# A change to a kernel

A Trainium2 kernel in Tile. Each change is traced through the code before it is run; then its result is given, and at the end why.

## The reference

~~~python
import jax, jax.numpy as jnp
from jax import lax
import numpy as np
D_MODEL = 1024
BATCH = 1
SEQ = 2048
DEPTH = 1
CHUNK = 64
Q_BLOCK = 128
EPS = 1e-6
SB_HEADS = 8
SB_HEAD_DIM = 64
SB_WIDTH = SB_HEADS * SB_HEAD_DIM
MLA_HEADS = 8
MLA_NOPE_DIM = 64
MLA_ROPE_DIM = 32
MLA_V_DIM = 64
MLA_Q_LORA = 384
MLA_KV_LORA = 256
MLA_QK_DIM = MLA_NOPE_DIM + MLA_ROPE_DIM
MLA_WIDTH = MLA_HEADS * MLA_V_DIM
ROPE_THETA = 10000.0
N_BRANCH = 2
IN_SPLIT_SIZES = (SB_WIDTH, SB_WIDTH, SB_WIDTH, SB_WIDTH,
                  MLA_Q_LORA, MLA_KV_LORA, MLA_ROPE_DIM, MLA_WIDTH,
                  N_BRANCH * D_MODEL)
IN_COLS = sum(IN_SPLIT_SIZES)
kernel_name = "hybrid_stickbreaking_mla_gated_block"
def rmsnorm(x, g):
    x32 = x.astype(jnp.float32)
    inv = lax.rsqrt(jnp.mean(x32 * x32, axis=-1, keepdims=True) + EPS)
    return (x32 * inv).astype(x.dtype) * g
def rope_tables(seq_len):
    half = MLA_ROPE_DIM // 2
    inv_freq = ROPE_THETA ** (-jnp.arange(half, dtype=jnp.float32) / half)
    ang = jnp.arange(seq_len, dtype=jnp.float32)[:, None] * inv_freq[None, :]
    return jnp.cos(ang), jnp.sin(ang)
def apply_rope(x, cos, sin):
    half = x.shape[-1] // 2
    x32 = x.astype(jnp.float32)
    x1, x2 = x32[..., :half], x32[..., half:]
    c, s = cos[None, :, None, :], sin[None, :, None, :]
    return jnp.concatenate([x1 * c - x2 * s, x1 * s + x2 * c], axis=-1).astype(x.dtype)
def to_query_blocks(q):
    b, s, h, d = q.shape
    return q.reshape(b, s // Q_BLOCK, Q_BLOCK, h, d).transpose(1, 0, 3, 2, 4)
def from_query_blocks(o):
    nb, b, h, qb, d = o.shape
    return o.transpose(1, 0, 3, 2, 4).reshape(b, nb * qb, h, d)
def stick_breaking_attention(q, k, v):
    seq_len = q.shape[1]
    scale = q.shape[-1] ** -0.5
    key_pos = jnp.arange(seq_len)
    qb = to_query_blocks(q)
    def block(args):
        q_blk, i = args
        q_pos = i * Q_BLOCK + jnp.arange(Q_BLOCK)
        z = jnp.einsum("bhqd,bshd->bhqs", q_blk, k).astype(jnp.float32) * scale
        strict = key_pos[None, :] < q_pos[:, None]
        log_beta = jax.nn.log_sigmoid(z)
        log_1m = jnp.where(strict, jax.nn.log_sigmoid(-z), 0.0)
        later = lax.cumsum(log_1m, axis=3, reverse=True) - log_1m
        w = jnp.where(strict, jnp.exp(log_beta + later), 0.0)
        return jnp.einsum("bhqs,bshd->bhqd", w.astype(v.dtype), v)
    o = lax.map(block, (qb, jnp.arange(qb.shape[0])))
    return from_query_blocks(o)
def chunk_causal_softmax_attention(q, k, v):
    seq_len = q.shape[1]
    scale = q.shape[-1] ** -0.5
    key_chunk = jnp.arange(seq_len) // CHUNK
    qb = to_query_blocks(q)
    def block(args):
        q_blk, i = args
        q_chunk = (i * Q_BLOCK + jnp.arange(Q_BLOCK)) // CHUNK
        allowed = key_chunk[None, :] <= q_chunk[:, None]
        z = jnp.einsum("bhqd,bshd->bhqs", q_blk, k).astype(jnp.float32) * scale
        p = jax.nn.softmax(jnp.where(allowed, z, -jnp.inf), axis=-1)
        return jnp.einsum("bhqs,bshd->bhqd", p.astype(v.dtype), v)
    o = lax.map(block, (qb, jnp.arange(qb.shape[0])))
    return from_query_blocks(o)
def setup_inputs(seed: int = 0) -> dict:
    key = jax.random.key(seed)
    ks = jax.random.split(key, 16)
    f32 = jnp.float32
    def nrm(k, shape, fan_in):
        return jax.random.normal(k, shape, f32) * (fan_in ** -0.5)
    def gain(k, n):
        return 1.0 + 0.01 * jax.random.normal(k, (DEPTH, n), f32)
    return {
        "x": jax.random.normal(ks[0], (BATCH, SEQ, D_MODEL), f32),
        "norm_in_g": gain(ks[1], D_MODEL),
        "w_in": nrm(ks[2], (DEPTH, D_MODEL, IN_COLS), D_MODEL),
        "b_gate": 0.1 * jax.random.normal(ks[3], (DEPTH, N_BRANCH * D_MODEL), f32),
        "q_norm_g": gain(ks[4], MLA_Q_LORA),
        "w_q_up": nrm(ks[5], (DEPTH, MLA_Q_LORA, MLA_HEADS * MLA_QK_DIM), MLA_Q_LORA),
        "kv_norm_g": gain(ks[6], MLA_KV_LORA),
        "w_kv_up": nrm(ks[7], (DEPTH, MLA_KV_LORA, MLA_HEADS * (MLA_NOPE_DIM + MLA_V_DIM)), MLA_KV_LORA),
        "w_o_sb": nrm(ks[8], (DEPTH, SB_WIDTH, D_MODEL), SB_WIDTH),
        "w_o_mla": nrm(ks[9], (DEPTH, MLA_WIDTH, D_MODEL), MLA_WIDTH),
        "w_out": nrm(ks[10], (DEPTH, D_MODEL, D_MODEL), D_MODEL),
        "norm_f_g": 1.0 + 0.01 * jax.random.normal(ks[11], (D_MODEL,), f32),
    }
def reference(x, norm_in_g, w_in, b_gate, q_norm_g, w_q_up, kv_norm_g, w_kv_up,
              w_o_sb, w_o_mla, w_out, norm_f_g):
    b, s, _ = x.shape
    cos, sin = rope_tables(s)
    offsets = [int(o) for o in np.cumsum(IN_SPLIT_SIZES)[:-1]]
    for l in range(DEPTH):
        h = rmsnorm(x, norm_in_g[l])
        proj = jnp.einsum("bsd,de->bse", h, w_in[l])
        (q_sb, k_sb, v_sb, gate_sb, c_q, c_kv, k_rope,
         gate_mla, gate_logits) = jnp.split(proj, offsets, axis=-1)
        o_sb = stick_breaking_attention(
            q_sb.reshape(b, s, SB_HEADS, SB_HEAD_DIM),
            k_sb.reshape(b, s, SB_HEADS, SB_HEAD_DIM),
            v_sb.reshape(b, s, SB_HEADS, SB_HEAD_DIM)).reshape(b, s, SB_WIDTH)
        y_sb = jnp.einsum("bsc,cd->bsd", o_sb * jax.nn.silu(gate_sb), w_o_sb[l])
        q = jnp.einsum("bsr,re->bse", rmsnorm(c_q, q_norm_g[l]), w_q_up[l])
        q = q.reshape(b, s, MLA_HEADS, MLA_QK_DIM)
        q_nope, q_rope = q[..., :MLA_NOPE_DIM], q[..., MLA_NOPE_DIM:]
        q_rope = apply_rope(q_rope, cos, sin)
        kv = jnp.einsum("bsr,re->bse", rmsnorm(c_kv, kv_norm_g[l]), w_kv_up[l])
        kv = kv.reshape(b, s, MLA_HEADS, MLA_NOPE_DIM + MLA_V_DIM)
        k_nope, v_mla = kv[..., :MLA_NOPE_DIM], kv[..., MLA_NOPE_DIM:]
        k_rope = apply_rope(k_rope[:, :, None, :], cos, sin)
        q_full = jnp.concatenate([q_nope, q_rope], axis=-1)
        k_full = jnp.concatenate(
            [k_nope, jnp.broadcast_to(k_rope, (b, s, MLA_HEADS, MLA_ROPE_DIM))], axis=-1)
        o_mla = chunk_causal_softmax_attention(q_full, k_full, v_mla).reshape(b, s, MLA_WIDTH)
        y_mla = jnp.einsum("bsc,cd->bsd", o_mla * jax.nn.silu(gate_mla), w_o_mla[l])
        g = jax.nn.sigmoid(gate_logits + b_gate[l]).reshape(b, s, N_BRANCH, D_MODEL)
        merged = g[:, :, 0, :] * y_sb + g[:, :, 1, :] * y_mla
        x = x + jnp.einsum("bsd,de->bse", merged, w_out[l])
    return rmsnorm(x, norm_f_g)
_drawn_inputs = setup_inputs
def setup_inputs(seed=0):
    import zlib
    import numpy as np
    out = dict(_drawn_inputs(seed))
    spreads = {}
    factors = {'norm_in_g': 8.0, 'b_gate': 7.292, 'q_norm_g': 8.0, 'kv_norm_g': 8.0, 'norm_f_g': 5.653}
    for name, (base, spread) in spreads.items():
        noise = np.random.default_rng([zlib.crc32(name.encode()), seed]).standard_normal(out[name].shape)
        drawn = base * np.exp(spread * noise) if base else spread * noise
        out[name] = __import__('jax').numpy.asarray(drawn.astype(out[name].dtype))
    for name, factor in factors.items():
        out[name] = (out[name] * factor).astype(out[name].dtype)
    return out
~~~

## The kernel

This version passes the check below. Parts that the changes do not touch are left out, as marked.

~~~python
from contextlib import ExitStack
import numpy as np
import concourse.bass as bass
import concourse.tile as tile
from concourse import mybir
F32 = mybir.dt.float32
F16 = mybir.dt.float16
AF = mybir.ActivationFunctionType
ALU = mybir.AluOpType
AX = mybir.AxisListType
P = 128
S = 2048
D = 1024
NB = S // P
KD = D // P
H = 8
WB = 384
EPS = 1e-6
HS = 2.0 ** 10
WS = 2.0 ** 14
PS = 2.0 ** 14
QS = 2.0 ** -20
TINY = 1e-30
NEG = -3.0e38
PLAN = [17] * 8 + [8] * 7 + [4]
SCALES = ("g", 5)
EARLY = 4
LEAD = 7
FIRST = 0
def block_kernel(tc, x, norm_in_g, w_in, w_ck, b_gate, q_norm_g, w_q_up, kv_norm_g, w_kv_up,
                 w_o_sb, w_o_mla, w_out, norm_f_g, rope, out):
    nc = tc.nc
    V, A, G, T, SP = nc.vector, nc.scalar, nc.gpsimd, nc.tensor, nc.sync
    with ExitStack() as ctx:
        const = ctx.enter_context(tc.tile_pool(name="const", bufs=1))
        big = ctx.enter_context(tc.tile_pool(name="big", bufs=1))
        fctx = ctx.enter_context(ExitStack())
        wfp = fctx.enter_context(tc.tile_pool(name="wfp", bufs=2, side="right"))
        wctx = fctx.enter_context(ExitStack())
        wst = wctx.enter_context(tc.tile_pool(name="wst", bufs=2, side="right"))
        sm = ctx.enter_context(tc.tile_pool(name="sm", bufs=6))
        dram = ctx.enter_context(tc.tile_pool(name="dram", bufs=1, space=bass.MemoryType.DRAM))
        qk_d = [dram.tile([P, 4, NB, 128], F16, name=f"qkd{b}") for b in range(H // 2)]
        v_d = [dram.tile([P, 2, NB, 128], F16, name=f"vd{b}") for b in range(H // 2)]
        mq_d = [dram.tile([P, 4, NB, 2, 128], F16, name=f"mqd{g}") for g in range(2)]
        mk_d = dram.tile([P, NB, H + 1, 128], F16, name="mkd")
        mv_d = dram.tile([P, NB, H, 128], F16, name="mvd")
        o_d = dram.tile([P, NB, 1024], F32, name="od")
        g_d = [dram.tile([P, 3072], F32, name=f"gd{i}") for i in range(NB)]
        g_in = const.tile([P, KD], F32, name="g_in")
        g_q = const.tile([P, 3], F32, name="g_q")
        g_kv = const.tile([P, 2], F32, name="g_kv")
        rp = const.tile([P, NB, 64], F32, name="rp")
        mhalf = const.tile([P, 1], F32, name="mhalf")
# ... lines 55 to 58 left out
        def largest_square(g, n, name):
            a = const.tile([P, 1], F32, name=name)
            t = const.tile([P, n], F32, name=name + "t")
            V.tensor_tensor(out=t, in0=g, in1=g, op=ALU.mult)
            V.tensor_reduce(out=a, in_=t, axis=AX.X, op=ALU.max)
            return a
# ... lines 65 to 67 left out
        wjunk = const.tile([P, 1024], mybir.dt.bfloat16, name="wjunk")
        def inv_rms(ssq, c1, c0, f):
            V.tensor_scalar(out=f, in0=ssq, scalar1=c1, scalar2=c0, op0=ALU.mult, op1=ALU.add)
            G.tensor_tensor(out=f, in0=f, in1=mhalf, op=ALU.pow)
        def bound_of(ss, g2, m, rm):
            V.tensor_reduce(out=m, in_=ss, axis=AX.X, op=ALU.add)
            if g2 is not None:
                V.tensor_tensor(out=m, in0=m, in1=g2, op=ALU.mult)
            G.partition_all_reduce(m, m, P, bass.bass_isa.ReduceOp.max)
            V.tensor_scalar(out=m, in0=m, scalar1=TINY, scalar2=None, op0=ALU.max)
            G.tensor_tensor(out=rm, in0=m, in1=mhalf, op=ALU.pow)
            V.tensor_tensor(out=m, in0=m, in1=rm, op=ALU.mult)
        def weight_tiles(kk, n):
            t = wst.tile([P, 3072], F32, name="w", tag="w")
            return [t[:, 1536 * a:1536 * (a + 1)].bitcast(F16)[:, 0:kk * n].rearrange("p (k c) -> p k c", c=n) for a in range(2)]
        def prep_w(src, kk, n, g, g2, name):
            m = const.tile([P, 1], F32, name=f"m_{name}")
            am = sm.tile([P, KD], F32, name="am", tag="am")
            kh = 4 if kk == 8 else kk
            st = []
            for k0 in range(0, kk, kh):
                s = wfp.tile([P, 4 * WB], F32, name="wf", tag="wf")[:, 0:kh * n].rearrange("p (k c) -> p k c", c=n)
                SP.dma_start(out=s, in_=src[:, k0:k0 + kh, :])
                for k in range(0, kh, 2):
                    A.activation(out=wjunk[:, 0:2 * n], in_=s[:, k:k + 2, :].rearrange("p k c -> p (k c)"), func=AF.Square,
                                 accum_out=am[:, (k0 + k) // 2:(k0 + k) // 2 + 1])
                st.append(s)
            gs = sm.tile([P, KD], F32, name="gs", tag="gs")
            rm = sm.tile([P, 1], F32, name="rm", tag="rm")
            bound_of(am[:, 0:kk // 2], g2, m, rm)
            V.tensor_scalar(out=gs[:, 0:kk], in0=g, scalar1=rm, scalar2=WS, op0=ALU.mult, op1=ALU.mult)
            hi, lo = weight_tiles(kk, n)
            for k in range(kk):
                s = st[k // kh][:, k % kh, :]
                A.activation(out=hi[:, k, :], in_=s, func=AF.Copy, scale=gs[:, k:k + 1])
                V.scalar_tensor_tensor(out=lo[:, k, :], in0=s, scalar=gs[:, k:k + 1], in1=hi[:, k, :],
                                       op0=ALU.mult, op1=ALU.subtract)
            return hi, lo, m
        def split(src, scale, hi, lo):
            A.activation(out=hi, in_=src, func=AF.Copy, scale=scale)
            V.scalar_tensor_tensor(out=lo, in0=src, scalar=scale, in1=hi, op0=ALU.mult, op1=ALU.subtract)
        def gemm(ps, xh, xl, wh, wl, kk, first=True, last=True):
            for k in range(kk):
                T.matmul(out=ps, lhsT=xh(k), rhs=wh(k), start=(k == 0), stop=False)
                T.matmul(out=ps, lhsT=xh(k), rhs=wl(k), start=False, stop=False)
                T.matmul(out=ps, lhsT=xl(k), rhs=wh(k), start=False, stop=(k == kk - 1))
        tps = []
        with ExitStack() as tctx:
            actx = tctx.enter_context(ExitStack())
            pctx = tctx.enter_context(ExitStack())
            pmm = pctx.enter_context(tc.tile_pool(name="pmm", bufs=2, space=bass.MemoryType.PSUM, side="right"))
            psum = actx.enter_context(tc.tile_pool(name="psum", bufs=2, space=bass.MemoryType.PSUM))
            un = actx.enter_context(tc.tile_pool(name="un", bufs=3))
            kvp = actx.enter_context(tc.tile_pool(name="kvp", bufs=3))
            one = actx.enter_context(tc.tile_pool(name="one", bufs=1))
            rctx = wctx.enter_context(ExitStack())
            mctx = wctx.enter_context(ExitStack())
            rows = rctx.enter_context(tc.tile_pool(name="rows", bufs=2, side="right"))
            more = []
            count = [0]
            def ps_mm():
                return pmm.tile([P, 512], F32, name="mm", tag="mm")
            def ps_z():
                return psum.tile([P, 1024], F32, name="z", tag="z")
            def ps_av():
                return psum.tile([P, 512], F32, name="av", tag="av")
            hT = [big.tile([P, 2 * KD, S // 2], F16, name=f"hT{a}", tag=f"big{a}") for a in range(2)]
            junk = rows.tile([P, WB], mybir.dt.bfloat16, name="junk", bufs=1)
            def u_tile():
                return un.tile([P, 1032], F32, name="U", tag="U")
            def b_tile():
                return un.tile([P, 1032], F32, name="B", tag="B")
            def hl_tile(n):
                count[0] += 1
                pool, bufs = (more[0], 3) if more and count[0] % 5 % 2 == 0 else (un, 2)
                return pool.tile([P, 2048], F16, name="hl", tag="hl", bufs=bufs)[:, 0:2 * n]
            def hlT_tile():
                pool, bufs = (more[0], 3) if more and count[0] % 5 % 2 == 0 else (un, 2)
                return pool.tile([P, 16, 128], F16, name="hlT", tag="hlT", bufs=bufs)
            def norm_x(i):
                xt = (b_tile() if i % 2 else u_tile())[:, 0:1024]
                SP.dma_start(out=xt, in_=x[i * P:(i + 1) * P, :])
                hl = (hlT_tile().rearrange("p a c -> p (a c)") if i % 2 else hl_tile(1024))
                ssq = sm.tile([P, 1], F32, name="ssq", tag="ssq")
                f = sm.tile([P, 1], F32, name="f", tag="f")
                A.activation(out=hl[:, 0:1024], in_=xt, func=AF.Square, accum_out=ssq)
                inv_rms(ssq, HS ** -2 / D, EPS * HS ** -2, f)
                split(xt, f, hl[:, 0:1024], hl[:, 1024:2048])
                SP.dma_start_transpose(out=hT[i // 8][:, :, i % 8 * P:(i % 8 + 1) * P], in_=hl)
            def proj(ps, i, wh, wl):
                hi = hT[i // 8][:, :, i % 8 * P:(i % 8 + 1) * P]
                gemm(ps, lambda k: hi[:, k, :], lambda k: hi[:, KD + k, :],
                     lambda k: wh[:, k, :], lambda k: wl[:, k, :], KD)
            def sb_prep(hp):
                wh, wl, m = prep_w(w_in[hp], KD, WB, g_in, g2_in, f"sb{hp}")
                zc = const.tile([P, 1], F32, name=f"zc{hp}")
                nzc = const.tile([P, 1], F32, name=f"nzc{hp}")
                of = const.tile([P, 1], F32, name=f"of{hp}")
                V.tensor_scalar(out=zc, in0=m, scalar1=m, scalar2=2.0 ** -11, op0=ALU.mult, op1=ALU.mult)
                V.tensor_scalar(out=nzc, in0=zc, scalar1=-1.0, scalar2=None, op0=ALU.mult)
                V.tensor_scalar(out=of, in0=m, scalar1=2.0 ** -4 / PS, scalar2=None, op0=ALU.mult)
                return wh, wl, zc, nzc, of
            def sb_project(hp, pre):
                wh, wl = pre[0:2]
                for i in range(NB):
                    ps = ps_mm()[:, 0:WB]
                    proj(ps, i, wh, wl)
                    if i % 2 == 0:
                        r = rows.tile([P, 1536], F16, name="r", tag="r", bufs=3)
                    rv = r.rearrange("p (a i l c) -> p a i l c", a=6, i=2, l=2)
                    split(ps.rearrange("p (a c) -> p a c", a=6), QS, rv[:, :, i % 2, 0, :], rv[:, :, i % 2, 1, :])
                    if i % 2:
                        rt = rows.tile([P, 9, 128], F16, name="rt", tag="rt", bufs=3)
# ... lines 181 to 186 left out
            def av_chunk(av, hl, vt, blk0, n, first, last):
                nb = n // P
                t = hlT_tile()
                SP.dma_start_transpose(out=t[:, 0:2 * nb, :], in_=hl)
                for j in range(nb):
                    v = vt[blk0 // 8][:, blk0 % 8 + j, :]
                    T.matmul(out=av[:, 0:64], lhsT=t[:, j, :], rhs=v[:, 0:64],
                             start=(first and j == 0), stop=False)
                    T.matmul(out=av[:, 0:64], lhsT=t[:, j, :], rhs=v[:, 64:128], start=False, stop=False)
                    T.matmul(out=av[:, 0:64], lhsT=t[:, nb + j, :], rhs=v[:, 0:64],
                             start=False, stop=(last and j == nb - 1))
            def o_group(col):
                cur = {}
                def put(av, f, i):
                    if i % 4 == 0:
                        cur["t"] = kvp.tile([P, 4, 64], F32, name="ot", tag="ot", bufs=2)
                    o = cur["t"][:, i % 4, :]
                    A.activation(out=o, in_=av[:, 0:64], func=AF.Copy, scale=f)
                    if i % 4 == 3:
                        (A if col == 960 else SP).dma_start(out=o_d[:, i - 3:i + 1, col:col + 64], in_=cur["t"])
                return put
            def kv_tiles(ks, vs):
                kt, vt = [], []
                for src, dst, nm in ((ks, kt, "kt"), (vs, vt, "vt")):
                    for a in range(2):
                        t = kvp.tile([P, 8, 128], F16, name=nm, tag=nm, bufs=3)
                        SP.dma_start(out=t, in_=src[:, 8 * a:8 * a + 8, :])
                        dst.append(t)
                return kt, vt
            def chunks(i):
                L = S - i * P
                return [(0, L)] if i >= 8 else [(0, L - 1024), (L - 1024, 1024)]
            def scores(z, kt, stats, b0, n, extra=None):
                subs = [(s, min(512, n - s)) for s in range(0, n, 512)]
                mats = [(st, kt) for st in stats] + ([extra] if extra else [])
                for a, (st, mv) in enumerate(mats):
                    half, o = mv[b0 // 8], b0 % 8
                    for s, c in subs:
                        T.matmul(out=z[:, s:s + c], lhsT=st,
                                 rhs=half[:, o + s // P:o + (s + c) // P, :].rearrange("p a b -> p (a b)"),
                                 start=(a == 0), stop=(a == len(mats) - 1))
            def load_q(src, q, swapped):
                G.dma_start(out=q, in_=src)
                G.dma_start(out=swapped[0:64], in_=src[64:128])
                G.dma_start(out=swapped[64:128], in_=src[0:64])
            def sb_units(h, pre):
                zc, nzc, of = pre[2:5]
                kt, vt = kv_tiles(qk_d[h // 2][:, h % 2], v_d[h // 2][:, h % 2])
                put = o_group(h * 64)
                for i in range(NB):
                    if i % 4 == 0:
                        qt4 = kvp.tile([P, 3, 4, 128], F16, name="qt", tag="qt", bufs=2)
                        load_q(qk_d[h // 2][:, 2 + h % 2, i:i + 4], qt4[:, 0], qt4[:, 1])
                    av = ps_av()
                    prev = None
                    cks = chunks(i)
                    for ci, (c0, n) in enumerate(cks):
                        z = ps_z()
                        scores(z, kt, [qt4[:, 0, i % 4, :], qt4[:, 1, i % 4, :]], i + c0 // P, n)
                        U, B = u_tile(), b_tile()
                        A.activation(out=U[:, 1:n + 1], in_=z[:, 0:n], func=AF.Sigmoid, scale=nzc)
                        A.activation(out=B[:, 0:n], in_=z[:, 0:n], func=AF.Sigmoid, scale=zc)
                        if ci == 0:
                            G.affine_select(out=U[:, 1:129], in_=U[:, 1:129], pattern=[[1, 128]], base=0,
                                            channel_multiplier=-1, compare_op=ALU.is_gt, fill=1.0)
                            G.affine_select(out=B[:, 0:128], in_=B[:, 0:128], pattern=[[1, 128]], base=0,
                                            channel_multiplier=-1, compare_op=ALU.is_gt, fill=0.0)
                            G.memset(U[:, 0:1], PS)
                        else:
                            V.tensor_copy(out=U[:, 0:1], in_=prev)
                        V.tensor_tensor_scan(out=U[:, 1:n + 1], data0=U[:, 1:n + 1], data1=U[:, 1:n + 1],
                                             initial=U[:, 0:1], op0=ALU.mult, op1=ALU.bypass)
                        prev = U[:, n:n + 1]
                        V.tensor_tensor(out=B[:, 0:n], in0=B[:, 0:n], in1=U[:, 0:n], op=ALU.mult)
                        hl = hl_tile(n)
                        hi, lo = hl[:, 0:n], hl[:, n:2 * n]
                        A.copy(out=hi, in_=B[:, 0:n])
                        V.tensor_tensor(out=lo, in0=B[:, 0:n], in1=hi, op=ALU.subtract)
                        av_chunk(av, hl, vt, i + c0 // P, n, ci == 0, ci == len(cks) - 1)
                    put(av, of, i)
                    yield
            def normed_ct(i, wh, wl, n, nk, m24, m14, cdim):
                ps = ps_mm()[:, 0:n]
                proj(ps, i, wh, wl)
                ssq = sm.tile([P, 1], F32, name="ssq", tag="ssq")
                f = sm.tile([P, 1], F32, name="f", tag="f")
                A.activation(out=junk[:, 0:cdim], in_=ps[:, 0:cdim], func=AF.Square, scale=m24, accum_out=ssq)
                inv_rms(ssq, 1.0 / cdim, EPS, f)
                V.tensor_tensor(out=f, in0=f, in1=m14, op=ALU.mult)
                c = rows.tile([P, 768], F16, name="c", tag="c")
                split(ps[:, 0:cdim], f, c[:, 0:cdim], c[:, cdim:2 * cdim])
                ct = rows.tile([P, 6, 128], F16, name="ct", tag="ct")
                SP.dma_start_transpose(out=ct[:, 0:2 * nk, :], in_=c[:, 0:2 * cdim])
                return ps, ct
            def scaled(m, e, name):
                t = const.tile([P, 1], F32, name=name)
                V.tensor_scalar(out=t, in0=m, scalar1=e, scalar2=None, op0=ALU.mult)
                return t
            def rotate(ps3, i, res):
                a = ps3.shape[1]
                t = sm.tile([P, 4, 32], F32, name="rt1", tag="rt1", bufs=2)[:, 0:a, :]
                c = rp[:, i, 0:32].unsqueeze(1).broadcast_to([P, a, 32])
                s0 = rp[:, i, 32:48].unsqueeze(1).broadcast_to([P, a, 16])
                s1 = rp[:, i, 48:64].unsqueeze(1).broadcast_to([P, a, 16])
                V.tensor_tensor(out=res, in0=ps3, in1=c, op=ALU.mult)
                V.tensor_tensor(out=t[:, :, 0:16], in0=ps3[:, :, 16:32], in1=s0, op=ALU.mult)
                V.tensor_tensor(out=t[:, :, 16:32], in0=ps3[:, :, 0:16], in1=s1, op=ALU.mult)
                V.tensor_tensor(out=res, in0=res, in1=t, op=ALU.add)
            def prep_up(w, kk, n, g, g2, name):
                wv = w.rearrange("(k p) e -> p k e", p=P)
                m = const.tile([P, 1], F32, name=f"m_{name}")
                am = sm.tile([P, KD], F32, name="am", tag="am")
                hn = n // 2
                st = []
                for c in range(2):
                    s = wfp.tile([P, 4 * WB], F32, name="wf", tag="wf")[:, 0:kk * hn].rearrange("p (k c) -> p k c", c=hn)
# ... lines 303 to 307 left out
                gs = sm.tile([P, KD], F32, name="gs", tag="gs")
                rm = sm.tile([P, 1], F32, name="rm", tag="rm")
# ... lines 310 to 316 left out
            def up(ct, nk, uh, ul, hn):
                z = ps_z()
                for c in range(2):
                    gemm(z[:, c * 512:c * 512 + hn], lambda k: ct[:, k, :], lambda k: ct[:, nk + k, :],
                         lambda k: uh[:, k, c * hn:(c + 1) * hn], lambda k: ul[:, k, c * hn:(c + 1) * hn], nk)
                return z
            def mq_prep():
                wh, wl, mcq = prep_w(w_in[4], KD, 384, g_in, g2_in, "cq")
                uh, ul, mq = prep_up(w_q_up, 3, 768, g_q, g2_q, "qu")
                m24, m14 = scaled(mcq, 2.0 ** -24, "cq24"), scaled(mcq, 2.0 ** -14, "cq14")
                return wh, wl, uh, ul, mq, m24, m14
            def mq_project(pre):
# ... lines 329 to 331 left out
                for i in range(NB):
                    ct, nxt = nxt, first(i + 1)
                    z = up(ct, 3, uh, ul, 384)
                    for g in range(2):
                        zg = z[:, g * 512:g * 512 + 384].rearrange("p (h c) -> p h c", h=4)
                        r = rows.tile([P, 1536], F16, name="r", tag="r", bufs=3)
                        rv = r[:, 0:1024].rearrange("p (h c) -> p h c", h=4)
                        split(zg[:, :, 0:64], QS, rv[:, :, 0:64], rv[:, :, 64:128])
                        rr = sm.tile([P, 4, 32], F32, name="rr", tag="rr", bufs=2)
# ... lines 341 to 346 left out
                        rt = rows.tile([P, 9, 128], F16, name="rt", tag="rt", bufs=3)
# ... lines 348 to 351 left out
            def mk_prep(mq):
# ... lines 353 to 355 left out
                mk = const.tile([P, 1], F32, name="mk")
                rmk = const.tile([P, 1], F32, name="rmk")
                fkn = const.tile([P, 1], F32, name="fkn")
                fkr = const.tile([P, 1], F32, name="fkr")
# ... lines 360 to 363 left out
                mzc = const.tile([P, 1], F32, name="mzc")
# ... lines 365 to 368 left out
            def mk_project(pre):
                wh, wl, uh, ul, m24, m14, fkn, fkr = pre[0:8]
                def first(i):
# ... lines 372 to 374 left out
                    r = rows.tile([P, 1536], F16, name="r", tag="r", bufs=3)
                    rr = sm.tile([P, 4, 32], F32, name="rr", tag="rr", bufs=2)
# ... lines 377 to 384 left out
                for i in range(NB):
                    (ct, r), nxt = nxt, first(i + 1)
                    z = up(ct, 2, uh, ul, 512)
                    zv = z.rearrange("p (h a c) -> p h a c", h=8, a=2)
                    rk = r[:, 0:1024].rearrange("p (h l c) -> p h l c", h=8, l=2)
                    split(zv[:, :, 0, :], fkn, rk[:, :, 0, :], rk[:, :, 1, :])
                    rvt = rows.tile([P, 1536], F16, name="r", tag="r", bufs=3)[:, 0:1024].rearrange("p (h l c) -> p h l c", h=8, l=2)
                    split(zv[:, :, 1, :], QS, rvt[:, :, 0, :], rvt[:, :, 1, :])
                    rt = rows.tile([P, 9, 128], F16, name="rt", tag="rt", bufs=3)
# ... lines 394 to 397 left out
            m3 = one.tile([P, NB, 128], F16, name="m3")
            def mla_units(h, pre):
                mzc = pre[8]
                if h == 0:
                    SP.dma_start(out=m3, in_=mk_d[:, :, 8, :])
                kt, vt = kv_tiles(mk_d[:, :, h, :], mv_d[:, :, h, :])
                put = o_group(512 + h * 64)
                for i in range(NB):
                    if i % 4 == 0:
                        qt4 = kvp.tile([P, 3, 4, 128], F16, name="qt", tag="qt", bufs=2)
# ... lines 408 to 412 left out
                    av = ps_av()
                    cks = chunks(i)
                    mx = sm.tile([P, 4], F32, name="mx", tag="mx")
                    ls = sm.tile([P, 2], F32, name="ls", tag="ls")
                    G.memset(mx, NEG)
                    zs = []
                    for ci, (c0, n) in enumerate(cks):
                        z = ps_z()
                        scores(z, kt, [qm[:, i % 4, 0, :], qt4[:, 2, i % 4, :]], i + c0 // P, n,
                               (qm[:, i % 4, 1, :], [m3[:, 0:8, :], m3[:, 8:16, :]]))
                        Z = u_tile() if ci == 0 else b_tile()
                        lo_c = 64 if ci == 0 else 0
                        if ci == 0:
                            G.memset(Z[64:128, 0:64], NEG)
                            V.tensor_scalar(out=Z[0:64, 0:64], in0=z[0:64, 0:64], scalar1=mzc[0:64], scalar2=None,
                                            op0=ALU.mult, op1=ALU.max, accum_out=mx[0:64, 2:3])
                        V.tensor_scalar(out=Z[:, lo_c:n], in0=z[:, lo_c:n], scalar1=mzc, scalar2=None,
                                        op0=ALU.mult, op1=ALU.max, accum_out=mx[:, ci:ci + 1])
                        zs.append(Z)
                    nb = sm.tile([P, 1], F32, name="nb", tag="nb")
                    V.tensor_reduce(out=nb, in_=mx, axis=AX.X, op=ALU.max, negate=True)
                    for ci, (c0, n) in enumerate(cks):
                        Z = zs[ci]
                        A.activation(out=Z[:, 0:n], in_=Z[:, 0:n], func=AF.Exp, bias=nb, accum_out=ls[:, ci:ci + 1])
                        hl = hl_tile(n)
                        hi, lo = hl[:, 0:n], hl[:, n:2 * n]
                        A.activation(out=hi, in_=Z[:, 0:n], func=AF.Copy, scale=PS)
                        V.scalar_tensor_tensor(out=lo, in0=Z[:, 0:n], scalar=PS, in1=hi,
                                               op0=ALU.mult, op1=ALU.subtract)
                        av_chunk(av, hl, vt, i + c0 // P, n, ci == 0, ci == len(cks) - 1)
                    f = sm.tile([P, 1], F32, name="fo", tag="fo")
                    if len(cks) == 2:
                        V.tensor_tensor(out=ls[:, 0:1], in0=ls[:, 0:1], in1=ls[:, 1:2], op=ALU.add)
                    V.reciprocal(out=f, in_=ls[:, 0:1])
                    put(av, f, i)
                    yield
            def gate_prep(b):
                c0 = b * WB
                wh, wl, m = prep_w(w_in[5 + b], KD, WB, g_in, g2_in, f"gt{b}")
                mf = scaled(m, 2.0 ** -24, f"gt24{b}")
                bc = max(0, 1024 - c0)
                bt = None
                if bc < WB:
                    bt = wst.tile([P, WB], F32, name="bt", tag="bt")
                    SP.dma_start(out=bt[:, bc:WB], in_=b_gate[0:1, c0 + bc - 1024:c0 + WB - 1024].broadcast_to([P, WB - bc]))
                return wh, wl, mf, bc, bt, c0
            def gate_project(pre, part):
                wh, wl, mf, bc, bt, c0 = pre
                for i in part:
                    ps = ps_mm()[:, 0:WB]
                    proj(ps, i, wh, wl)
                    go = wst.tile([P, WB], F32, name="go", tag="go", bufs=2)
                    if bc > 0:
                        A.activation(out=go[:, 0:min(bc, WB)], in_=ps[:, 0:min(bc, WB)], func=AF.Copy, scale=mf)
                    if bc < WB:
                        V.scalar_tensor_tensor(out=go[:, bc:WB], in0=ps[:, bc:WB], scalar=mf, in1=bt[:, bc:WB],
                                               op0=ALU.mult, op1=ALU.add)
                    G.dma_start(out=g_d[i][:, c0:c0 + WB], in_=go)
                    yield
            pre = {}
            prepare = {
                "sb": sb_prep, "mq": lambda b: mq_prep(), "mk": lambda b: mk_prep(pre["mq", 0][4]), "g": gate_prep}
            project = {
                "sb": sb_project, "mq": lambda b, p: mq_project(p), "mk": lambda b, p: mk_project(p),
# ... lines 477 to 480 left out
            def prep(j):
                if j < len(steps):
                    kind, b = steps[j]
                    kind = kind[0:1] if kind[0] == "g" else kind
                    if (kind, b) not in pre:
                        pre[kind, b] = prepare[kind](b)
            def tail_scale(ws, name):
                m = const.tile([P, 1], F32, name=f"m_{name}")
                am = const.tile([P, 8], F32, name=f"am_{name}")
                V.memset(am, 0.0)
                j = 0
                for w in ws:
                    wv = w.rearrange("(k p) e -> p k e", p=P)
                    for k in range(wv.shape[1]):
                        s = wfp.tile([P, 4 * WB], F32, name="wf", tag="wf")[:, 0:1024]
# ... lines 496 to 498 left out
                r = const.tile([P, 1], F32, name=f"r_{name}")
# ... lines 500 to 502 left out
            def resident(j, ws):
                t = big.tile([P, 16, 1024], F16, name=f"WHL{j}", tag=f"big{j}")
                k0 = 0
                for w, r in ws:
                    wv = w.rearrange("(k p) e -> p k e", p=P)
                    for k in range(wv.shape[1]):
                        s = wfp.tile([P, 4 * WB], F32, name="wf", tag="wf")[:, 0:1024]
                        SP.dma_start(out=s, in_=wv[:, k, :])
                        split(s, r, t[:, k0, :], t[:, 8 + k0, :])
                        k0 += 1
                return t[:, 0:8, :], t[:, 8:16, :]
            W = {}
            def scales():
                mow = const.tile([P, 1], F32, name="mow")
                m_o, r_o = tail_scale([w_o_sb, w_o_mla], "wo")
                m_w, r_w = tail_scale([w_out], "wout")
                V.tensor_scalar(out=mow, in0=m_o, scalar1=m_w, scalar2=2.0 ** -56, op0=ALU.mult, op1=ALU.mult)
                W["s"] = r_o, r_w, mow
            def dense_stream():
                prep(0)
                for j, (kind, b) in enumerate(steps):
# ... lines 524 to 528 left out
                    if kind == "mk":
                        rctx.close()
                        more.append(mctx.enter_context(tc.tile_pool(name="more", bufs=3, side="right", reuse_waits="tile")))
# ... lines 532 to 536 left out
            def ps_y():
                return tps[0].tile([P, 512], F32, name="y")
            def ps_yo():
                return tps[1].tile([P, 512], F32, name="yo")
            tl = []
            def token_split(u, hl, ut, name):
                am = sm.tile([P, 1], F32, name=f"am{name}", tag=f"am{name}")
                r = sm.tile([P, 1], F32, name=f"r{name}", tag=f"r{name}")
                V.tensor_reduce(out=am, in_=u, axis=AX.X, op=ALU.max, apply_absolute_value=True)
                V.tensor_scalar(out=am, in0=am, scalar1=TINY, scalar2=None, op0=ALU.max)
                V.reciprocal(out=r, in_=am)
                V.tensor_scalar(out=r, in0=r, scalar1=PS, scalar2=None, op0=ALU.mult)
                split(u, r, hl[:, 0:1024], hl[:, 1024:2048])
                SP.dma_start_transpose(out=ut, in_=hl)
                return am
            ahead = {}
            def gated(i):
                if i % 3 == 1:
                    g = wst.tile([P, 3072], F32, name="w", tag="w")
                    b = wst.tile([P, 3072], F32, name="w", tag="w")
                    ot = b[:, 0:1024]
                    hl, ut = b[:, 1024:2048].bitcast(F16), b[:, 2048:3072].bitcast(F16).rearrange("p (a c) -> p a c", c=128)
                else:
                    tp = tl[i % 3 // 2]
                    g = tp.tile([P, 3072], F32, name="gt", bufs=1)
                    ot = tp.tile([P, 1024], F32, name="ot2", bufs=1)
                    hl = tp.tile([P, 2048], F16, name="hla", bufs=1)
                    ut = tp.tile([P, 16, 128], F16, name="uta", bufs=1)
                ga, gl = g[:, 0:1024], g[:, 1024:3072]
                if i < 2:
                    SP.dma_start(out=g, in_=g_d[i])
                    SP.dma_start(out=ot, in_=o_d[:, i, :])
                else:
                    SP.dma_start(out=ga, in_=g_d[i][:, 0:1024])
                    SP.dma_start(out=ot, in_=o_d[:, i, :])
                    SP.dma_start(out=gl, in_=g_d[i][:, 1024:3072])
                V.tensor_tensor(out=ot[:, 0:512], in0=ot[:, 0:512], in1=ga[:, 0:512], op=ALU.mult)
                V.scalar_tensor_tensor(out=ot[:, 512:1024], in0=ot[:, 512:1024], scalar=pre["mk", 0][9], in1=ga[:, 512:1024],
                                       op0=ALU.mult, op1=ALU.mult)
                A.activation(out=g if i < 2 else ga, in_=g if i < 2 else ga, func=AF.Sigmoid)
                V.tensor_tensor(out=ot, in0=ot, in1=ga, op=ALU.mult)
                am = token_split(ot, hl, ut, "a")
                if i >= 2:
                    A.activation(out=gl, in_=gl, func=AF.Sigmoid)
                ahead[i] = [gl, ut, am]
            def merge(i):
# ... lines 583 to 593 left out
                hl = tl[1].tile([P, 2048], F16, name="hlb", bufs=2)
                mt = tl[1].tile([P, 16, 128], F16, name="utb", bufs=2)
                ahead[i] += [mt, token_split(mg, hl, mt, "b")]
            def finish(i):
                if "gf" not in W:
                    W["gf"] = tl[-1].tile([P, D], F32, name="gf", bufs=1)
                    SP.dma_start(out=W["gf"], in_=norm_f_g.broadcast_to([P, D]))
                gl, ut, am1, mt, am2 = ahead.pop(i)
                xo = tl[-1].tile([P, 1024], F32, name="xt", bufs=3)
                SP.dma_start(out=xo, in_=x[i * P:(i + 1) * P, :])
                f = sm.tile([P, 1], F32, name="fy", tag="fy")
                V.tensor_scalar(out=f, in0=am2, scalar1=am1, scalar2=W["s"][2], op0=ALU.mult, op1=ALU.mult)
                for n in range(2):
                    ps = ps_yo()
                    gemm(ps, lambda k: mt[:, k, :], lambda k: mt[:, 8 + k, :],
                         lambda k: W["w"][0][:, k, n * 512:(n + 1) * 512],
                         lambda k: W["w"][1][:, k, n * 512:(n + 1) * 512], 8)
                    V.scalar_tensor_tensor(out=xo[:, n * 512:(n + 1) * 512], in0=ps, scalar=f,
                                           in1=xo[:, n * 512:(n + 1) * 512], op0=ALU.mult, op1=ALU.add)
                ssq = sm.tile([P, 1], F32, name="ssq", tag="ssq")
                fi = sm.tile([P, 1], F32, name="f", tag="f")
                A.activation(out=wjunk, in_=xo, func=AF.Square, accum_out=ssq)
                inv_rms(ssq, 1.0 / D, EPS, fi)
                V.scalar_tensor_tensor(out=xo, in0=xo, scalar=fi, in1=W["gf"], op0=ALU.mult, op1=ALU.mult)
                SP.dma_start(out=out[i * P:(i + 1) * P, :], in_=xo)
            def advance(n):
                for _ in range(n):
                    next(ds, None)
            for i in range(LEAD):
                norm_x(i)
# ... lines 624 to 630 left out
            for h in range(2 * H):
                if h == 2 * H - 1:
                    mctx.close()
                    more.clear()
                    tl.append(tctx.enter_context(tc.tile_pool(name="tl0", bufs=1, side="right", reuse_waits="tile")))
                it = sb_units(h, pre["sb", h // 2]) if h < H else mla_units(h - H, pre["mk", 0])
                tot = sum(S - i * P for i in range(NB))
                cum, done = 0, 0
                for i, _ in enumerate(it):
                    cum += S - i * P
                    want = PLAN[h] * cum // tot
                    advance(want - done)
                    done = want
                    if h == 2 * H - 1 and i == EARLY:
                        gated(0)
            advance(10 ** 6)
            gated(1)
            actx.close()
            tl.append(tctx.enter_context(tc.tile_pool(name="tl", bufs=2, reuse_waits="tile")))
            tps.append(tctx.enter_context(tc.tile_pool(name="tpy", bufs=6, space=bass.MemoryType.PSUM, reuse_waits="tile")))
# ... lines 651 to 653 left out
            tps.append(tctx.enter_context(tc.tile_pool(name="tpo", bufs=2, space=bass.MemoryType.PSUM, side="right", reuse_waits="tile")))
# ... lines 655 to 660 left out
def _rope_rows():
    half = 16
    inv = (np.float32(10000.0) ** (-np.arange(half, dtype=np.float32) / np.float32(half))).astype(np.float32)
    ang = np.arange(S, dtype=np.float32)[:, None] * inv[None, :]
    c, s = np.cos(ang), np.sin(ang)
    t = np.concatenate([c, c, -s, s], axis=1).astype(np.float32) * np.float32(QS)
    return np.ascontiguousarray(t[::-1].reshape(NB, P, 64).transpose(1, 0, 2))
def kernel(x, norm_in_g, w_in, b_gate, q_norm_g, w_q_up, kv_norm_g, w_kv_up,
           w_o_sb, w_o_mla, w_out, norm_f_g):
    import concourse.bacc as _bacc
    from concourse.bass_utils import run_bass_kernel_spmd as _run
    def cols(g):
        return np.ascontiguousarray(np.asarray(g).reshape(-1, P).T)
    def rowblock(a):
        return a.reshape(KD, P, -1).transpose(1, 0, 2)
# ... lines 676 to 680 left out
    ins = [
        ("x", np.ascontiguousarray(np.asarray(x)[0, ::-1])),
        ("norm_in_g", cols(norm_in_g)),
        ("w_in", np.stack([rowblock(w[:, c]) for c in blocks])),
        ("w_ck", rowblock(w[:, 2432:2720])),
        ("b_gate", np.asarray(b_gate)),
# ... lines 687 to 698 left out
    for name, a in ins:
        a = np.ascontiguousarray(a)
        arrays[f"in_{name}_dram"] = a
        args.append(nc.dram_tensor(f"in_{name}_dram", a.shape, mybir.dt.from_np(a.dtype), kind="ExternalInput").ap())
    args.append(nc.dram_tensor("out_0_dram", (S, D), F32, kind="ExternalOutput").ap())
# ... lines 704 to 709 left out
~~~

## The check

Each version is built for the chip and then run in the instruction-level simulator with its race detector on. The run must end, and the outputs must be finite and agree with the reference within bounds. A version can fail by a data race, a semaphore race, a deadlock, NaN or inf, wrong values, a read of memory that it has not written, or a refusal by the build. The simulator fills memory that was never written with NaN and refuses most reads of bytes that still belong to an earlier tile. Tile gives a tile its slot at its first write; tiles of one tag take their slots in the order in which the code first writes them, while other ready work may be reordered; a deadlock over slots is found when the kernel is built.

## Change 1, to the kernel above

~~~diff
--- before.py
+++ after.py
@@ -1,3 +1,4 @@
+from collections import deque
 from contextlib import ExitStack
 import numpy as np
 import concourse.bass as bass
@@ -110,7 +111,8 @@
             for k in range(kk):
                 T.matmul(out=ps, lhsT=xh(k), rhs=wh(k), start=(k == 0), stop=False)
                 T.matmul(out=ps, lhsT=xh(k), rhs=wl(k), start=False, stop=False)
-                T.matmul(out=ps, lhsT=xl(k), rhs=wh(k), start=False, stop=(k == kk - 1))
+                last_pe[0] = T.matmul(out=ps, lhsT=xl(k), rhs=wh(k), start=False, stop=(k == kk - 1))
+        last_pe = [None]
         tps = []
         with ExitStack() as tctx:
             actx = tctx.enter_context(ExitStack())
@@ -184,17 +186,35 @@
                         G.dma_start(out=v_d[hp][:, :, i - 1:i + 1].rearrange("p a i c -> p a (i c)"),
                                      in_=r[:, 0:512].rearrange("p (a n) -> p a n", a=2))
                     yield
-            def av_chunk(av, hl, vt, blk0, n, first, last):
+            second, third = deque(), deque()
+            def run_third(keep):
+                while len(third) > keep:
+                    third.popleft()()
+            def run_second(keep):
+                while len(second) > keep:
+                    second.popleft()()
+            def weigh(unit, vt, blk0, n, first, last, fill, done):
+                run_third(2 if more else 1)
+                hl = hl_tile(n)
+                fill(hl[:, 0:n], hl[:, n:2 * n])
                 nb = n // P
                 t = hlT_tile()
                 SP.dma_start_transpose(out=t[:, 0:2 * nb, :], in_=hl)
-                for j in range(nb):
-                    v = vt[blk0 // 8][:, blk0 % 8 + j, :]
-                    T.matmul(out=av[:, 0:64], lhsT=t[:, j, :], rhs=v[:, 0:64],
-                             start=(first and j == 0), stop=False)
-                    T.matmul(out=av[:, 0:64], lhsT=t[:, j, :], rhs=v[:, 64:128], start=False, stop=False)
-                    T.matmul(out=av[:, 0:64], lhsT=t[:, nb + j, :], rhs=v[:, 0:64],
-                             start=False, stop=(last and j == nb - 1))
+                def values():
+                    if first:
+                        unit["av"] = ps_av()
+                    av = unit["av"]
+                    with tc.issue_after(last_pe[0].ins):
+                        for j in range(nb):
+                            v = vt[blk0 // 8][:, blk0 % 8 + j, :]
+                            T.matmul(out=av[:, 0:64], lhsT=t[:, j, :], rhs=v[:, 0:64],
+                                     start=(first and j == 0), stop=False)
+                            T.matmul(out=av[:, 0:64], lhsT=t[:, j, :], rhs=v[:, 64:128], start=False, stop=False)
+                            T.matmul(out=av[:, 0:64], lhsT=t[:, nb + j, :], rhs=v[:, 0:64],
+                                     start=False, stop=(last and j == nb - 1))
+                    if last:
+                        done(av)
+                third.append(values)
             def o_group(col):
                 cur = {}
                 def put(av, f, i):
@@ -222,7 +242,7 @@
                 for a, (st, mv) in enumerate(mats):
                     half, o = mv[b0 // 8], b0 % 8
                     for s, c in subs:
-                        T.matmul(out=z[:, s:s + c], lhsT=st,
+                        last_pe[0] = T.matmul(out=z[:, s:s + c], lhsT=st,
                                  rhs=half[:, o + s // P:o + (s + c) // P, :].rearrange("p a b -> p (a b)"),
                                  start=(a == 0), stop=(a == len(mats) - 1))
             def load_q(src, q, swapped):
@@ -237,8 +257,7 @@
                     if i % 4 == 0:
                         qt4 = kvp.tile([P, 3, 4, 128], F16, name="qt", tag="qt", bufs=2)
                         load_q(qk_d[h // 2][:, 2 + h % 2, i:i + 4], qt4[:, 0], qt4[:, 1])
-                    av = ps_av()
-                    prev = None
+                    unit = {}
                     cks = chunks(i)
                     for ci, (c0, n) in enumerate(cks):
                         z = ps_z()
@@ -252,18 +271,19 @@
                             G.affine_select(out=B[:, 0:128], in_=B[:, 0:128], pattern=[[1, 128]], base=0,
                                             channel_multiplier=-1, compare_op=ALU.is_gt, fill=0.0)
                             G.memset(U[:, 0:1], PS)
-                        else:
-                            V.tensor_copy(out=U[:, 0:1], in_=prev)
-                        V.tensor_tensor_scan(out=U[:, 1:n + 1], data0=U[:, 1:n + 1], data1=U[:, 1:n + 1],
-                                             initial=U[:, 0:1], op0=ALU.mult, op1=ALU.bypass)
-                        prev = U[:, n:n + 1]
-                        V.tensor_tensor(out=B[:, 0:n], in0=B[:, 0:n], in1=U[:, 0:n], op=ALU.mult)
-                        hl = hl_tile(n)
-                        hi, lo = hl[:, 0:n], hl[:, n:2 * n]
-                        A.copy(out=hi, in_=B[:, 0:n])
-                        V.tensor_tensor(out=lo, in0=B[:, 0:n], in1=hi, op=ALU.subtract)
-                        av_chunk(av, hl, vt, i + c0 // P, n, ci == 0, ci == len(cks) - 1)
-                    put(av, of, i)
+                        def stick(U=U, B=B, n=n, ci=ci, c0=c0, i=i, unit=unit, last=(ci == len(cks) - 1)):
+                            if ci > 0:
+                                V.tensor_copy(out=U[:, 0:1], in_=unit["prev"])
+                            V.tensor_tensor_scan(out=U[:, 1:n + 1], data0=U[:, 1:n + 1], data1=U[:, 1:n + 1],
+                                                 initial=U[:, 0:1], op0=ALU.mult, op1=ALU.bypass)
+                            unit["prev"] = U[:, n:n + 1]
+                            V.tensor_tensor(out=B[:, 0:n], in0=B[:, 0:n], in1=U[:, 0:n], op=ALU.mult)
+                            def fill(hi, lo):
+                                A.copy(out=hi, in_=B[:, 0:n])
+                                V.tensor_tensor(out=lo, in0=B[:, 0:n], in1=hi, op=ALU.subtract)
+                            weigh(unit, vt, i + c0 // P, n, ci == 0, last, fill, lambda av: put(av, of, i))
+                        second.append(stick)
+                        run_second(1)
                     yield
             def normed_ct(i, wh, wl, n, nk, m24, m14, cdim):
                 ps = ps_mm()[:, 0:n]
@@ -410,7 +430,7 @@
                         G.dma_start(out=qm.rearrange("p i a c -> p (i a c)"), in_=src.rearrange("p i a c -> p (i a c)"))
                         G.dma_start(out=qt4[0:64, 2], in_=src[64:128, :, 0, :])
                         G.dma_start(out=qt4[64:128, 2], in_=src[0:64, :, 0, :])
-                    av = ps_av()
+                    unit = {}
                     cks = chunks(i)
                     mx = sm.tile([P, 4], F32, name="mx", tag="mx")
                     ls = sm.tile([P, 2], F32, name="ls", tag="ls")
@@ -431,20 +451,22 @@
                         zs.append(Z)
                     nb = sm.tile([P, 1], F32, name="nb", tag="nb")
                     V.tensor_reduce(out=nb, in_=mx, axis=AX.X, op=ALU.max, negate=True)
-                    for ci, (c0, n) in enumerate(cks):
-                        Z = zs[ci]
-                        A.activation(out=Z[:, 0:n], in_=Z[:, 0:n], func=AF.Exp, bias=nb, accum_out=ls[:, ci:ci + 1])
-                        hl = hl_tile(n)
-                        hi, lo = hl[:, 0:n], hl[:, n:2 * n]
-                        A.activation(out=hi, in_=Z[:, 0:n], func=AF.Copy, scale=PS)
-                        V.scalar_tensor_tensor(out=lo, in0=Z[:, 0:n], scalar=PS, in1=hi,
-                                               op0=ALU.mult, op1=ALU.subtract)
-                        av_chunk(av, hl, vt, i + c0 // P, n, ci == 0, ci == len(cks) - 1)
-                    f = sm.tile([P, 1], F32, name="fo", tag="fo")
-                    if len(cks) == 2:
-                        V.tensor_tensor(out=ls[:, 0:1], in0=ls[:, 0:1], in1=ls[:, 1:2], op=ALU.add)
-                    V.reciprocal(out=f, in_=ls[:, 0:1])
-                    put(av, f, i)
+                    def softmax(cks=cks, zs=zs, ls=ls, nb=nb, unit=unit, i=i):
+                        f = sm.tile([P, 1], F32, name="fo", tag="fo")
+                        for ci, (c0, n) in enumerate(cks):
+                            Z = zs[ci]
+                            A.activation(out=Z[:, 0:n], in_=Z[:, 0:n], func=AF.Exp, bias=nb, accum_out=ls[:, ci:ci + 1])
+                            def fill(hi, lo, Z=Z, n=n):
+                                A.activation(out=hi, in_=Z[:, 0:n], func=AF.Copy, scale=PS)
+                                V.scalar_tensor_tensor(out=lo, in0=Z[:, 0:n], scalar=PS, in1=hi,
+                                                       op0=ALU.mult, op1=ALU.subtract)
+                            weigh(unit, vt, i + c0 // P, n, ci == 0, ci == len(cks) - 1, fill,
+                                  lambda av: put(av, f, i))
+                        if len(cks) == 2:
+                            V.tensor_tensor(out=ls[:, 0:1], in0=ls[:, 0:1], in1=ls[:, 1:2], op=ALU.add)
+                        V.reciprocal(out=f, in_=ls[:, 0:1])
+                    second.append(softmax)
+                    run_second(1)
                     yield
             def gate_prep(b):
                 c0 = b * WB
@@ -630,6 +652,8 @@
                     norm_x(i + LEAD)
             for h in range(2 * H):
                 if h == 2 * H - 1:
+                    run_second(0)
+                    run_third(0)
                     mctx.close()
                     more.clear()
                     tl.append(tctx.enter_context(tc.tile_pool(name="tl0", bufs=1, side="right", reuse_waits="tile")))
@@ -643,6 +667,8 @@
                     done = want
                     if h == 2 * H - 1 and i == EARLY:
                         gated(0)
+            run_second(0)
+            run_third(0)
             advance(10 ** 6)
             gated(1)
             actx.close()
~~~

### Trace

1. Hunks in order.
- Import of `deque`.
- `gemm` stores its last matmul in `last_pe[0]`.
- `av_chunk` becomes `weigh`: the hl fill and transpose are immediate, while the value matmuls and `done(av)` go into `third`. It touches tags hl, hlT and av.
- `scores` also stores `last_pe[0]`.
- `sb_units` defers scan, multiply and weigh in `second` (tags U, B).
- `mla_units` defers exp, weigh and reciprocal in `second` (tags U, B, fo, ls, nb).
- Both queues are flushed before head 15 and again after the head loop.

2. Late binding. Does a deferred closure see a later `i`, `n` or `B`? `stick` binds U, B, n, ci, c0, i, unit and last as defaults, and its `fill` and lambda read those parameters. `softmax` binds cks, zs, ls, nb, unit and i, and its `fill` binds Z and n. `first`, `last`, `blk0` and `vt` are arguments of `weigh`. `put`, `of` and `vt` belong to one generator per head and are not rebound. Every value is the intended one.

3. Slots of U and B (3 each), stick branch. Chunk c+1 writes U and B, then `run_second(1)` runs stick c, which copies `unit["prev"]`, a column of U of chunk c-1. Live U tiles are c+1, c and c-1, which is exactly 3. Chunk c+2 takes the slot of c-1, and the last read of c-1 is traced by then. At most 2 B tiles are live. In MLA, unit i has one U and at most one B, with one softmax pending, so 2 of 3 are in use. No slot waits on a later reader.

4. hl and hlT. With `more` empty, `run_third(1)` leaves one pending hlT before a new one is taken, giving 2 against `bufs=2`. With `more` set, 2 are pending plus 1 new. `count[0] % 5 % 2 == 0` sends remainders 0, 2 and 4 to `more` and 1 and 3 to `un`. Any three consecutive counts put at most 2 in each pool, within 3 and 2. hl is read only by the immediate fill and transpose. Both queues are emptied before `mctx.close()`, so no pending closure holds a tile of the closed pool.

5. vt (3 slots, two tiles per head). The next head's second vt tile needs the slot of this head's `vt[0]`. At a head's end, pending work is stick or softmax 15 (blk0 15) and values of units 14 and possibly 13. All use `blk0 // 8 == 1`, which is `vt[1]`. The last use of `vt[0]` was unit 7, traced long before. The slot wait can be met.

6. av and PSUM. `ps_av()` is called in the first values closure of a unit, and closures run in FIFO order, so the matmuls with `start` set only on the first chunk's j=0 keep their order. z takes 4 banks, av 2 and mm 2, a total of 8 as before. Each av is a full-bank tile, so no other accumulation group shares its bank.

7. `issue_after(last_pe[0].ins)`. Could this edge close a cycle? `last_pe[0]` is a matmul already traced. Values never run before some `scores` call, so it is not None. The edge points backwards. By steps 3 to 5, slot waits also point to readers already traced. No cycle appears in the printed lines.

8. fo in MLA. `f` is taken at the start of `softmax` and written by `V.reciprocal` at its end. The `done` that reads it is in `third`; inside the same softmax, could `run_third` pop it? The last chunk's closure is appended after that chunk's `run_third`, so it runs only in a later weigh or flush. The reciprocal is traced first. ls is added after both exps.

9. Consumers of what `put` writes. `put` stores four units at once when `i % 4 == 3`, into `o_d[:, i-3:i+1, col:col+64]`. Head 15 is MLA head 7, so col = 512 + 448 = 960. `gated(0)` is called in the driver at `h == 2 * H - 1 and i == EARLY`, with EARLY = 4, and executes `SP.dma_start(out=ot, in_=o_d[:, 0, :])`, all 1024 columns. The question is whether put(3) of head 15 has been traced by then.

10. Head 15 by hand. Both queues are empty and `more` is cleared, so `keep` is 1. Units 0 to 7 have two chunks each (a, b).
- Unit 0: softmax0 is appended; nothing runs.
- Unit 1: softmax0 runs. Weigh 0a leaves third [0a]; weigh 0b leaves [0a, 0b].
- Unit 2: softmax1 runs. Weigh 1a pops 0a, leaving [0b, 1a]; weigh 1b pops 0b with put(0), leaving [1a, 1b].
- Unit 3: softmax2 runs, with put(1); third is [2a, 2b].
- Unit 4: softmax3 runs, with put(2); third is [3a, 3b].
Then comes the yield with i = 4. put(3) sits in 3b, which is popped only by weigh 4b inside unit 5.

11. Does anything close the gap? Between the yield and `gated(0)` stands only `advance(want - done)`. It drives `dense_stream`, whose lines are partly left out, but the diff adds no flush there, and both `run_second(0)`/`run_third(0)` pairs are elsewhere: before head 15 and after the head loop. In the old code put(3) was traced in unit 3, one unit before the call.

12. Consequence. Blocks 0 to 3 at columns 960:1024 of `o_d` have no writer before `gated(0)` reads block 0. Dependencies follow tracing order, so the later store is ordered after the read (WAR), and the read gets bytes nobody wrote. This is therefore not an unordered race. The simulator holds NaN there. `ot[:, 512:1024]` is multiplied by the gate, and `token_split` splits the row into `hl`, which feeds the matmuls of `merge(0)`, so block 0 of the output would be spoilt. Head 14's columns were flushed before head 15 and are sound. `gated(1)` runs after the final flush and is sound.

13. Weighing. The slot, closure and edge questions close on printed lines. The o_d read is certain on every schedule, because it is fixed by code order. It is met when `gated(0)` loads its row; NaN afterwards is its effect. The forecast is a failure by reading never-written DRAM.

Verdict before the run: it reads memory that it has not written, or goes out of bounds (chance of passing: 4 in 100).

### Result

The version produced NaN or inf.

~~~text
NonfiniteError: od_84 has 8192 nan elements, 6.25%
~~~

## Trying a fix

Steps 10 to 12 found this: `gated(0)` reads `o_d` (`od_84`) before put(3) of head 15. 128 partitions times columns 960:1024 give 8192 elements, 6.25% of block 0's 131072. Repair must trace that store first; `EARLY = 5` does so without draining the queues.

~~~diff
--- before.py
+++ after.py
@@ -26,5 +26,5 @@
 PLAN = [17] * 8 + [8] * 7 + [4]
 SCALES = ("g", 5)
-EARLY = 4
+EARLY = 5
 LEAD = 7
 FIRST = 0
~~~

In unit 5, weigh 4a pops 3a and weigh 4b pops 3b, so put(3) stores columns 960:1024 before `gated(0)`. `want` is 4*8960//17408 = 2 after unit 4 and 4*10368//17408 = 2 after unit 5, so no dense step moves. Tile counts stay the same; the shifted order could still meet a slot deadlock or expose a later fault, which looks unlikely. Chance of passing: 91 in 100.

The patched version passed the check.

The pass confirms that with `EARLY = 5` the store of put(3) comes before `gated(0)` reads its row; the patched version was not run on a chip. The patch cures the fault and leaves both queues and the whole change in place. It traces `gated(0)` one unit of head 15 later. The pass tests the deferral, the `issue_after` edge and the flushes only together, and proves none of them alone.

## Why change 1 failed

The deciding rule is that dependencies follow tracing order: a load is ordered only after stores traced before it. The rule comes from Tile, which tracks reads and writes through each tile's access history as the code is traced. Before the change, `put` ran inside its own unit, so each group of four was stored by the yield of its last unit, and `EARLY = 4` left one unit to spare. A chip would be harmed too: the load would take whatever DRAM held there, and block 0's output rows would be computed from it.

The trace in hindsight. The forecast was right about the failure and its cause; the check reported the unwritten bytes as NaN. Step 10 decided it, with step 9 supplying the 1024-column read.

Step 5 is loose at "values of units 14 and possibly 13". At a head's end `third` holds the values of units 13 and 14 with one kept, and 12, 13 and 14 once `more` is set. All still use `vt[1]`, so its conclusion stands.

Step 4 did not treat the moment when `more` fills with two `un` tiles pending; `dense_stream` is partly left out there. The patched version keeps that code, so its pass settles the doubt for the build and simulator, as it does the slot and `issue_after` doubts of steps 3 to 7.

To carry over. When a change defers stores into a queue, recount at each consumer traced before the queue is emptied which queued stores, grouped stores included, have been traced by then.
